# A change to a kernel

A Trainium2 kernel in raw Bass. Each change is traced through the code before it is run; then its result is given, and at the end why.

## The inputs

From the reference program:

~~~python
D_MODEL = 1024
BATCH = 1
SEQ = 512
DEPTH = 2
HEAD_DIM = 64
BLOCK = 128
DIFF_HEADS = 6
DIFF_QK_DIM = HEAD_DIM // 2
DIFF_V_DIM = HEAD_DIM
DIFF_WIDTH = DIFF_HEADS * DIFF_V_DIM
GMLP_GROUPS = 4
GMLP_GROUP_DIM = 64
GMLP_WIDTH = GMLP_GROUPS * GMLP_GROUP_DIM
CHUNK = 128
SWA_HEADS = 6
SWA_KV_HEADS = 2
SWA_GROUP = SWA_HEADS // SWA_KV_HEADS
SWA_WIDTH = SWA_HEADS * HEAD_DIM
WINDOW = 128
MIX_WIDTH = DIFF_WIDTH + GMLP_WIDTH + SWA_WIDTH
IN_SIZES = (DIFF_HEADS * 2 * DIFF_QK_DIM, DIFF_HEADS * 2 * DIFF_QK_DIM, DIFF_WIDTH,
            GMLP_WIDTH, GMLP_WIDTH,
            SWA_WIDTH, SWA_KV_HEADS * HEAD_DIM, SWA_KV_HEADS * HEAD_DIM)
IN_WIDTH = 384 + 384 + 384 + 256 + 256 + 384 + 128 + 128
D_FF = ((-(-8 * D_MODEL // 3) + 255) // 256) * 256
PLE_DIM = 256
N_ATTN_HEADS = DIFF_HEADS + SWA_HEADS
ALIBI_MAX_EXP = 8.0
EPS = 1e-6
NEG_INF = -1e30
RET_HEADS = 4
RET_DK = 128
RET_DV = 128
RET_CHUNK = 128
RET_THETA = 10000.0
DIL_HEADS = 8
DIL_DH = 64
def setup_inputs(seed=0):
    out = dict(first_inputs(seed))
    for name, value in second_inputs(seed + 1).items():
        if name != "x":
            out[name + "_2"] = value
    return out
def setup_inputs(seed=0):
    import zlib
    import numpy as np
    out = dict(_drawn_inputs(seed))
    spreads = {}
    factors = {'lam_q2': 6.723,
     'gmlp_ln_b': 4.587,
     'swa_sinks': 5.18,
     'g_ple_gate': 3.877,
     'ffn_pre_norm_2': 4.539,
     'gla_b_a_2': 5.654,
     'ffn_post_norm_2': 4.741}
    for name, (base, spread) in spreads.items():
        noise = np.random.default_rng([zlib.crc32(name.encode()), seed]).standard_normal(out[name].shape)
        drawn = base * np.exp(spread * noise) if base else spread * noise
        out[name] = __import__('jax').numpy.asarray(drawn.astype(out[name].dtype))
    for name, factor in factors.items():
        out[name] = (out[name] * factor).astype(out[name].dtype)
    return out
~~~

## The kernel

This version passes the check below. Parts that the changes do not touch are left out, as marked.

~~~python
import math
from contextlib import ExitStack
import numpy as np
import concourse.bass as bass
from concourse import mybir
F32 = mybir.dt.float32
F32R = mybir.dt.float32r
I32 = mybir.dt.int32
ACT = mybir.ActivationFunctionType
ALU = mybir.AluOpType
AX = mybir.AxisListType
P = 128
D = 1024
S = 512
# ... lines 15 to 22 left out
PLAIN, PAIRS_ST = 10, 17
BLOCK = UNIT // 2
A11, A12, S1, S3, S2, S4, A22 = range(7)
B11, T1, T2, B21, B22, T3, T4 = range(7)
# ... lines 27 to 50 left out
def linears():
    out = []
    for l in range(LAYERS):
        out += [(f"a_in{l}", 18, 18, 16 if l else 8), (f"a_out{l}", 8, 0, 9), (f"a_ffn_in{l}", PLAIN, PLAIN + PAIRS_ST, 16),
                (f"a_ffn_out{l}", FT, 0, FT), (f"a_ple_up{l}", 2, 0, 0), (f"a_gate{l}", 8, 11, 8)]
    for l in range(LAYERS):
        n, cat = ((28, 8), (25, 8))[l]
        out += [(f"b_pre_in{l}", PLAIN, PLAIN + PAIRS_ST, 8 if l else 16), (f"b_pre_out{l}", FT, 0, FT),
                (f"b_mix_in{l}", n, n, 8), (f"b_mix_out{l}", 8, 0, cat),
                (f"b_post_in{l}", PLAIN, PLAIN + PAIRS_ST, 8), (f"b_post_out{l}", FT, 0, FT)]
# ... lines 61 to 66 left out
    for name, n, banks, moving in linears():
# ... lines 68 to 89 left out
def program(nc, x_in, p_in, weights, cols_in, gmlp_in, dist_in, ident_in, rotary_in,
# ... lines 91 to 93 left out
    with ExitStack() as ctx:
# ... lines 95 to 110 left out
        w_lo, w_sum = sb_shared("w_lo", [P, RING, UNIT], F32, F32R)
# ... lines 112 to 151 left out
        bank = ctx.enter_context(nc.psum_tensor("bank", [P, 8, 512], F32))
        banks = [bank[:, i, :] for i in range(8)]
# ... lines 154 to 207 left out
        st_sum, st_hi, st_lo = sem("st_sum"), sem("st_hi"), sem("st_lo")
        st_prod, st_copy, st_u = sem("st_prod"), sem("st_copy"), sem("st_u")
        form_sum, form_hi, form_lo = sem("form_sum"), sem("form_hi"), sem("form_lo")
        gate_begun = sem("gate_begun")
# ... lines 212 to 264 left out
        FIRST = [sum(a + b for a, b in WORK[:n]) for n in range(len(WORK) + 1)]
        UNIT_SLOT, UNIT_EARLY = {}, {}
        for s in range(9, 18):
            last = 8 * (s - 8) - 1
            UNIT_SLOT[s] = max(n for n in range(SLOTS) if FIRST[n] <= last and sum(WORK[n]))
# ... lines 270 to 308 left out
        PT_ACT = [sum(pt_by_act(q) for q in range(p + 1)) for p in range(PAIRS)]
# ... lines 310 to 330 left out
        B_FIRST = [sum(a + b for a, b in B_WORK[:n]) for n in range(len(B_WORK) + 1)]
# ... lines 332 to 380 left out
            SQUARES[n], SQ[n], USED[n], STEP[n], SUMS[n] = parts, n_sq, n_used, n_step, n_sums
            n_sq += len(parts)
            n_used += len(parts) - (2 if n in TWO_STEPS else 0)
            n_step += 2 if n in TWO_STEPS else 1
            n_sums += 2 if n in TWO_STEPS else n not in DIRECT
        def part(half):
            return slice(0, S) if half is None else HALF[half]
        def blocks(half):
            return range(TB) if half is None else range(2 * half, 2 * half + 2)
        def used(name, i):
            return USED[name] + i - (name in TWO_STEPS and i > KT - 1)
        def sq_at(name, i):
            k, half = SQUARES[name][i]
            return sq[:, k % 4, part(half)]
        def summed_by_pe(name, half):
            if (name, half) == ("final", 1):
                return 3
            return KT - DIRECT.get(name, KT)
        def turned(name, half):
            return (half is not None or name not in DIRECT) and (name, half) != ("final", 1)
        def last_square(name, half):
            return SQUARES[name].index((KT - 1, half))
        GATE_ITEMS = SQUARES["a_ple0"]
        def half_before(l, name):
            return 6 * l + (3 if name == "a_gate" else 0)
        XR, n_xr = {}, 0
        for n in [f"a_{k}{l}" for l in range(LAYERS) for k in ("mix", "ffn", "ple")] + [
                f"b_{k}{l}" for l in range(LAYERS) for k in ("pre", "mix", "post")]:
            XR[n] = n_xr
            n_xr += 16 if n[0] == "a" and n[2] in "mp" or n == "b_post1" else 8
        XIN = {"a_in1": "a_ple0", "b_pre_in0": "a_ple1", "b_pre_in1": "b_post0"}
        for l in range(LAYERS):
            XIN.update({f"a_ffn_in{l}": f"a_mix{l}", f"a_gate{l}": f"a_ffn{l}", f"b_mix_in{l}": f"b_pre{l}",
                        f"b_post_in{l}": f"b_mix{l}"})
        XIN = {k: XR[v] for k, v in XIN.items()}
        FFN = {n: FT * i for i, n in enumerate(("a_ffn_in0", "a_ffn_in1", "b_pre_in0", "b_post_in0", "b_pre_in1",
                                                "b_post_in1"))}
        def ffn_no(name):
            return FFN[name.replace("out", "in")] // FT
        class Pairs:
            def __init__(self, name):
                L, i = lin[name], ffn_no(name)
                self.u0, self.e0, self.i = L.u0, L.e0, i
                self.f0 = FFN[name] + PLAIN // 2
                self.g0 = L.e0 + PLAIN
                self.sum0, self.hi0, self.lo0 = 4 * PAIRS_ST * i, (7 * PAIRS_ST + 4) * i, (7 * PAIRS_ST + 4) * i
                self.prod0, self.copy0, self.u_0 = (7 * PAIRS_ST + 3) * i, 3 * PAIRS_ST * i, PAIRS_ST * i
                self.slot0 = L.u0 + PLAIN
                self.form0 = 7 * i
                self.loads0 = (16 * ((PAIRS_ST + 1) // 2) * i, 16 * (PAIRS_ST // 2) * i)
                m = 4 if name[0] == "a" else 0
                wide = lambda t: t.rearrange("p a (b c) -> p (a b) c", c=S // 2)
                late = [wide(mvl[:, m + j:m + j + 2, :]) for j in (0, 2)]
                self.both = {B21: mvh[:, m:m + 4, :]}
                split = lambda j: mvh[:, m:m + 4, :].rearrange("p k (j c) -> p j k c", j=2)[:, j]
                def homes(y, big, scr):
                    ys = [wide(y[:, 2 * j:2 * j + 2, :]) for j in range(1, 4)]
                    tail = [wide(big[:, FT + 2 * j:FT + 2 * j + 2, :]) for j in range(3)]
                    return {B11: ys[0], T3: ys[1], T1: ys[2], B21: tail[0], B22: tail[1], T2: tail[2],
                            T4: wide(scr[:, 6:8, :])}
                self.full, self.low = homes(y, big, scr), homes(y_r, big_r, scr_r)
                tabs = [tab_r[:, 1024 * j:1024 * (j + 1)].rearrange("p (a c) -> p a c", c=S // 2) for j in range(2)]
                pair = lambda t: t.rearrange("p (s a) (b c) -> p s (a b) c", s=2, c=S // 2)
                self.normal = [pair(y[:, 2:6, :]), pair(big[:, FT:FT + 4, :])]
                self.high = {B11: wide(scr_r[:, 8:10, :]), T1: tabs[0], T2: tabs[1]}
                self.high.update({B21: split(0), B22: late[0], T3: self.low[B21], T4: self.low[B22]})
                self.low.update({B21: split(1), B22: late[1]})
            def block(self, of, form, n=1):
                at = (2 * (self.slot0 % RING) + form) % 8
                return of[:, at // 2:(at + n + 1) // 2, :].rearrange("p a b -> p (a b)")[
                    :, at % 2 * BLOCK:at % 2 * BLOCK + n * BLOCK]
            def hi(self, form, n=1):
                return self.block(w_hi, form, n)
            def lo(self, form, n=1):
                return self.block(w_lo, form, n)
            def sum(self, form, n=1):
                return self.block(w_sum, form, n)
            def raw(self, p, row, half):
                return w_raw[:, (self.slot0 + 2 * (p % 2) + row) % RING, half * BLOCK:(half + 1) * BLOCK]
# ... lines 460 to 468 stand in the diff
                return self.side_bank(p)[:, 0:S // 2] if self.wide(p) else self.side_bank(p)[:, S // 2:S]
            def sides(self, p, part):
                at = 0 if p % 2 else 2
                return bank[:, at:at + 2, part * S // 2:(part + 1) * S // 2]
        def pair_loop(eng, first, last, body):
            with eng.Fori(0, (last - first) // 2) as t:
                for j in range(2):
                    body(t, first + j)
            if (last - first) % 2:
                body(0, last - 1)
        parted = scr[:, 2:4, :]
        fifth = scr[:, 5, :].rearrange("p (a c) -> p a c", c=S // 2)
        DOWN_BEFORE = {"b_mix_in0": "b_pre_out0", "b_mix_in1": "b_pre_out1", "b_pre_in1": "b_post_out0"}
        def hidden_slot(name):
            return 0 if name[0] == "a" else 4
        Z_AT = {(4, 1): (0, 1), (5, 0): (2, 3)}
        EXP_AT, LN_AT, LOG_AT = (5, 0), (6, 0), (6, 0)
        SUM_AT = {(7 + h, 0): h for h in range(GLA_H)}
        KEY_AT = {(8 + h, 1): h for h in range(GLA_H)}
        GV_AT = {(10 + i, 0): i for i in range(8)}
        KV_AT = {(12 + 2 * h, 1): (h, 0) for h in range(GLA_H)}
        KV_AT.update({(13 + 2 * h, 0): (h, 1) for h in range(GLA_H)})
        O_AT = {(13 + 2 * h, 1): (h, 0) for h in range(GLA_H)}
        O_AT.update({(14 + 2 * h, 0): (h, 1) for h in range(GLA_H)})
        STATS_AT = {(14 + 2 * h, 1): h for h in range(GLA_H)}
        NORM_AT = {(15 + 2 * h, 0): h for h in range(GLA_H)}
        TURN_AT = {(18, 1): 0, (20, 1): 1, (22, 1): 2, (24, 0): 3}
        GATED0 = 2 * LAYERS + RET_H
        block = ctx.enter_context(nc.Block())
        @block.sync
        def _(sp):
            def load(u, slot):
                return sp.dma_start(w_raw[:, slot, :], weights[bass.ds(u, 1), :, :].rearrange("u p n -> p (u n)"))
            sp.dma_start(cols[:, :], cols_in).then_inc(cols_loaded, 16)
            for u in range(RING):
                load(u, u).then_inc(w_loaded[u], 16)
                for k in ((0,), (1,), (2, 3), (4, 5, 6, 7))[u]:
                    sp.dma_start(x[:, k, :], x_in[:, k, :]).then_inc(x_loaded[k], 16)
            sp.dma_start(ident[:, :], ident_in).then_inc(consts, 16)
            def plain(c0, c1, w0, after=None):
                for c in range(c0, min(c0 + RING, c1)) if after else ():
                    p = PAIRS_ST - 1 - (PAIRS_ST - 1 - (c - c0) // 2) % 2
                    if (c - c0) % 2:
                        sp.wait_ge(st_lo, after.lo0 + 7 * (p + 1) + 2)
                    else:
                        sp.wait_ge(st_sum, after.sum0 + 4 * (p + 1))
                    load(w0 + c, c % RING).then_inc(w_loaded[c % RING], 16)
                c0 += RING if after else 0
                turns = (c1 - c0) // RING
                if turns:
                    with sp.Fori(0, turns) as t:
                        for j in range(RING):
                            sp.wait_ge(w_lo_ready, t * RING + c0 - RING + j + 1)
                            load(t * RING + w0 + c0 + j, (c0 + j) % RING).then_inc(w_loaded[(c0 + j) % RING], 16)
                for c in range(c0 + turns * RING, c1):
                    sp.wait_ge(w_lo_ready, c - RING + 1)
                    load(w0 + c, c % RING).then_inc(w_loaded[c % RING], 16)
            def pairs(name):
                L, st = lin[name], Pairs(name)
                def load_row(t, p, row):
                    slot = (st.slot0 + 2 * (p % 2) + row) % RING
                    load(t * 4 + L.w0 + PLAIN + 2 * p + row, slot).then_inc(st_loaded[p % 2][row], 16)
                for p in range(2):
                    sp.wait_ge(w_lo_ready, L.u0 + PLAIN - RING + 2 * p + 2)
                    load_row(0, p, 0)
                    load_row(0, p, 1)
                def body(t, p):
                    if p == 2:
                        sp.wait_ge(st_lo, st.lo0 + 5)
                    else:
                        sp.wait_ge(st_sum, t * 8 + st.sum0 + 4 * (p - 1))
                    load_row(t, p, 0)
                    sp.wait_ge(st_lo, t * 14 + st.lo0 + 7 * (p - 1) + {2: 4, 3: 3}.get(p, 2))
                    load_row(t, p, 1)
                body(0, 2)
                body(0, 3)
                pair_loop(sp, 4, PAIRS_ST, body)
            c0, after = RING, None
            for name in [n for n in lin if in_pairs(n)]:
# ... lines 548 to 753 left out
        def _(act):
# ... lines 755 to 873 left out
            def ffn_in(name):
# ... lines 875 to 879 left out
                def form_high(form):
                    order = (B11, T1, T2, T3, B22, B21, T4)
# ... lines 882 to 885 left out
                def high(form, src, more=1):
                    nc.scalar.activation(st.hi(form), src, ACT.Copy).then_inc(st_hi, more)
                def raw_high(t, p, form, row, half, more=1):
                    act.wait_ge(st_loaded[p % 2][row], t * 16 + st.loads0[p % 2] + 16 * (p // 2 + 1))
                    high(form, st.raw(p, row, half), more)
                def sum_high(t, q, form, more=1):
                    act.wait_ge(st_sum, t * 8 + st.sum0 + 4 * q + (S1, S2, S4, S3).index(form) + 1)
                    high(form, st.sum(form), more)
# ... lines 894 to 911 left out
                def period(t, p):
# ... lines 913 to 922 left out
                    if p == 1:
                        silu_pair(t, 0)
                        sum_high(t, 1, S4)
# ... lines 926 to 931 left out
                    if q < PAIRS_ST:
# ... lines 933 to 940 left out
                    if q < PAIRS_ST:
# ... lines 942 to 946 left out
                    if p != 1:
                        raw_high(t, p, A22, 1, 1, 1 if q < PAIRS_ST else 3)
                    if p:
                        sixth_copy(t, p)
                    if q < PAIRS_ST:
                        sum_high(t, q, S2)
                        product_done(t, p, 5)
                        raw_high(t, q, A12, 0, 1)
# ... lines 955 to 957 left out
                    if p:
                        silu_pair(t, p)
                        if q < PAIRS_ST:
                            sum_high(t, q, S4)
                    if q == PAIRS_ST - 1:
# ... lines 963 to 965 left out
                def first_high(form, n, more=1):
                    act.wait_ge(st_sum, st.sum0 + n)
                    high(form, st.sum(form), more)
                for s in range(PLAIN - RING):
# ... lines 970 to 974 left out
                    if s == 5:
                        form_high(T1)
                        form_high(T2)
# ... lines 978 to 984 left out
                first_high(S2, 3, 2)
                raw_high(0, 0, A12, 0, 1)
                first_high(S4, 4)
                act.wait_ge(unit_done, L.u0 + PLAIN)
                form_high(B21)
# ... lines 990 to 992 left out
                pair_loop(act, 2, PAIRS_ST - 2, period)
                period(0, PAIRS_ST - 2)
                period(0, PAIRS_ST - 1)
            def down_high(in_name, i):
                c, st = lin[in_name].u0 + PLAIN + i, Pairs(in_name)
                act.wait_ge(st_prod, st.prod0 + 7 * (PAIRS_ST - 1) + (5, 7, 7, 10)[i])
# ... lines 999 to 1311 left out
        def _(dve):
# ... lines 1313 to 1382 left out
            def enter_halves(name, gain, norm, update, beside):
                L = lin[name]
                low_weights(L.u0 + 1)
                def low(k, half):
                    at = part(half)
                    dve.wait_ge(mv_hi, L.m0 + KT * half + k + 1)
                    nc.vector.scalar_tensor_tensor(out=mvl[:, k, at], in0=x[:, k, at], scalar=col(gain, k),
                                                   in1=mvh[:, k, at].bitcast(F32), op0=ALU.mult,
                                                   op1=ALU.subtract).then_inc(mv_lo, 1)
                for half in range(2):
                    spread_ready(norm, half)
                    for k in range(KT + 1):
# ... lines 1395 to 1398 left out
                        if k:
                            low(k - 1, half)
# ... lines 1401 to 1418 left out
            def enter_mixed(l):
                L, gain, mixed = lin[f"b_post_in{l}"], f"b_post{l}", add_mix(l)
                def low(k):
                    dve.wait_ge(mv_hi, L.m0 + k + 1)
                    nc.vector.scalar_tensor_tensor(out=mvl[:, k, :], in0=x[:, k, :], scalar=col(gain, k),
                                                   in1=mvh[:, k, :].bitcast(F32), op0=ALU.mult,
                                                   op1=ALU.subtract).then_inc(mv_lo, 1)
                for k in range(KT - 1):
                    mixed(k)
                low(0)
                low(1)
                mixed(KT - 1)
                for k in range(2, KT):
                    low(k)
            def ffn_in(name):
# ... lines 1434 to 1448 left out
                        scalar=col(name[:-1].replace("a_ffn_in", "a_pre_ffn").replace("_in", "") + name[-1], k),
                        in1=banks[BCAST][:, :].rearrange("p (a c) -> p a c", c=S // 2), op0=ALU.mult, op1=ALU.mult)
                    if k == 3:
                        last.then_inc(form_sum, 1)
                    if k == KT - 1:
                        last.then_inc(dve_chain, 1)
                        chain.n += 1
                def form_low(form):
                    order = (B11, T1, T2, B21, B22, T3, T4)
                    dve.wait_ge(form_hi, st.form0 + order.index(form) + 1)
                    nc.vector.tensor_tensor(st.low[form], st.full[form], st.high[form].bitcast(F32),
                                            ALU.subtract).then_inc(form_lo, 1)
                def low(form, src, more, n=1):
                    nc.vector.tensor_tensor(st.lo(form, n), src, st.hi(form, n).bitcast(F32),
                                            ALU.subtract).then_inc(st_lo, more)
                def high_ready(t, q, n):
                    dve.wait_ge(st_hi, t * 14 + st.hi0 + 7 * q + n)
                def summed(t, q, form, a, b):
                    nc.vector.tensor_tensor(st.sum(form), a, b, ALU.add).then_inc(st_sum, 1)
                def sum_ready(t, q, n):
                    dve.wait_ge(st_sum, t * 8 + st.sum0 + 4 * q + n)
                def product_done(t, p, n):
                    dve.wait_ge(st_prod, t * 14 + st.prod0 + 7 * p + n)
                def first_sum(t, q):
                    dve.wait_ge(st_loaded[q % 2][1], t * 16 + st.loads0[q % 2] + 16 * (q // 2 + 1))
                    summed(t, q, S1, st.raw(q, 1, 0), st.raw(q, 1, 1))
                def second_sum(t, q):
                    sum_ready(t, q, 1)
                    summed(t, q, S2, st.sum(S1), st.raw(q, 0, 0))
                def fourth_sum(t, q):
                    sum_ready(t, q, 2)
                    summed(t, q, S4, st.sum(S2), st.raw(q, 0, 1))
                def third_sum(t, q):
                    summed(t, q, S3, st.raw(q, 0, 0), st.raw(q, 1, 0))
                def hidden(t, p):
                    product_done(t, p + 1, 3)
                    dve.wait_ge(silu_done, t * 2 + st.f0 + p + 1)
                    dve.wait_ge(st_u, t * 2 + st.u_0 + p + 1)
                    dst = big[:, bass.ds(t * 2 + PLAIN // 2 + p, 1), :].rearrange("p a b -> p (a b)")
                    nc.vector.scalar_tensor_tensor(out=dst, in0=st.chain_bank(p)[:, :], scalar=-1.0,
                                                   in1=g1[:, p % 2, :], op0=ALU.mult,
                                                   op1=ALU.mult).then_inc(hidden_ready, 1)
                def down_low(i):
                    dve.wait_ge(mv_hi, lin[name.replace("in", "out")].m0 + i + 1)
                    at = hidden_slot(name) + i
                    nc.vector.tensor_tensor(mvl[:, at, :], big[:, i, :], mvh[:, at, :].bitcast(F32),
                                            ALU.subtract).then_inc(mv_lo, 1)
                def last_half(t, p):
                    product_done(t, p, 7)
                    chained = st.chain_bank(p)
                    nc.vector.tensor_tensor(chained[:, S // 2:S], chained[:, 0:S // 2], fifth[:, p % 2, :],
                                            ALU.add).then_inc(st_u, 1)
                def period(t, p):
                    q = p + 1
                    more = q < PAIRS_ST
                    if p == 1:
                        high_ready(t, q, 1)
                        low(S3, st.sum(S3), 1)
                    if more:
                        high_ready(t, q, 2)
                        low(A11, st.raw(q, 0, 0), 1)
                        product_done(t, p, 2)
                        first_sum(t, q)
                    else:
                        down_low(0)
                        down_low(1)
                    if p:
                        hidden(t, p - 1)
                        high_ready(t, q, 3 if p == 1 else 4)
                        low(A22, st.raw(p, 1, 1), 1 if more else 2)
                    if more:
                        product_done(t, p, 4)
                        second_sum(t, q)
                        sum_ready(t, q, 2)
                        if p > 1:
                            low(S1, st.sum(S1, 2), 2, 2)
                        elif p:
                            high_ready(t, q, 4)
                            low(S1, st.sum(S1), 1)
# ... lines 1528 to 1543 stand in the diff
                        halves = lambda a: a.rearrange("p (j c) -> p j c", j=2)
# ... lines 1545 to 1551 stand in the diff
                        nc.vector.tensor_tensor(g1[:, p % 2, :], st.side_bank(p)[:, :], parted[:, (p + 1) % 2, :],
                                                ALU.add).then_inc(bank_free, 1)
                        if more:
# ... lines 1555 to 1564 stand in the diff
                    for k in range(KT):
                        normal(k)
                        if k == 1:
                            unit(4)
                    full = st.full
                    dve.wait_ge(dve_chain, chain.n)
                    nc.vector.tensor_tensor(full[T1], full[B11], full[T3], ALU.subtract).then_inc(form_sum, 1)
                    unit(5)
                    dve.wait_ge(form_sum, st.form0 + 2)
                    nc.vector.scalar_tensor_tensor(out=full[T2], in0=full[T1], scalar=-1.0, in1=full[B22], op0=ALU.mult,
                                                   op1=ALU.subtract).then_inc(form_sum, 1)
                    nc.vector.tensor_tensor(full[T3], full[B22], full[T3], ALU.subtract).then_inc(form_sum, 3)
                    dve.wait_ge(form_sum, st.form0 + 3)
                    nc.vector.scalar_tensor_tensor(out=full[T4], in0=full[T2], scalar=-1.0, in1=full[B21], op0=ALU.mult,
                                                   op1=ALU.subtract).then_inc(form_sum, 1)
                    unit(6)
                    form_low(B11)
                    form_low(T1)
                    unit(7)
                    high_ready(0, 0, 2)
                    low(A11, st.raw(0, 0, 0), 2)
                    first_sum(0, 0)
                    third_sum(0, 0)
                    form_low(T2)
                    dve.wait_ge(unit_done, L.u0 + PLAIN - 1)
                    second_sum(0, 0)
                    dve.wait_ge(st_sum, st.sum0 + 3)
                    summed(0, 0, S4, st.sum(S2), st.raw(0, 0, 1))
                    high_ready(0, 0, 4)
                    low(S1, st.sum(S1, 2), 2, 2)
                    unit(8)
                    high_ready(0, 0, 7)
                    low(A12, st.raw(0, 0, 1), 1)
                    high_ready(0, 0, 8)
                    low(S2, st.sum(S2, 2), 2, 2)
                    unit(9)
                    for form in (B21, B22, T3, T4):
                        form_low(form)
                    period(0, 0)
                    period(0, 1)
                    pair_loop(dve, 2, PAIRS_ST - 2, period)
                    period(0, PAIRS_ST - 2)
                    period(0, PAIRS_ST - 1)
                    hidden(0, PAIRS_ST - 1)
                tail()
            def ffn_out(name):
                L, slot0 = lin[name], hidden_slot(name)
                def body(t, s):
                    dve.wait_ge(mv_hi, t * RING + L.m0 + s + 1)
                    src = big[:, bass.ds(t * RING + s, 1), :].rearrange("p a b -> p (a b)")
                    nc.vector.tensor_tensor(mvl[:, slot0 + s % 4, :], src, mvh[:, slot0 + s % 4, :].bitcast(F32),
                                            ALU.subtract).then_inc(mv_lo, 1)
                if name[0] == "a":
                    dve.wait_ge(p_hi, int(name[-1]) + 1)
                    nc.vector.tensor_tensor(mvl[:, 4:6, :], y[:, 0:2, :], mvh[:, 4:6, :].bitcast(F32),
                                            ALU.subtract).then_inc(p_lo, 1)
                for f in range(4, 6):
                    body(0, f)
                with dve.Fori(0, (FT - 6) // RING) as t:
                    for j in range(RING):
                        body(t, 6 + j)
            def window_low(l, b):
                dve.wait_ge(mv_hi, moved(l, f"w{b}") + 1)
                nc.vector.tensor_tensor(window_cat(mvl, b), banks[OUT][:, 0:3 * P].rearrange("p (a b) -> p a b", b=P),
                                        window_cat(mvh, b).bitcast(F32), ALU.subtract).then_inc(mv_lo, 1)
            def mixer_unit(s):
                L, m = lin["b_mix_in0"], B_TILES[s]
                src, i = banks[LIN[s % 4 if s < B_DENSE else s % 2]], s - 4
                dve.wait_ge(unit_done, L.u0 + s + 1)
                if not 0 <= i < 16:
                    nc.vector.tensor_tensor(big[:, m, :], src[:, :], rstd_b[:, :], ALU.mult).then_inc(bank_free, 1)
                    return
                cos, sin, step = (2, 3, 32) if i < 8 else (0, 1, 64)
                dve.wait_ge(tables_scaled, 2 if i < 8 else 4)
                ge(dve, rotated, i - 1)
                for p0 in range(0, P, 2 * step):
                    for a, b in ((p0, p0 + step), (p0 + step, p0)):
                        nc.vector.tensor_tensor(swapped[b:b + step, i % 2, :], src[a:a + step, :],
                                                y[a:a + step, sin, :], ALU.mult)
                nc.vector.tensor_tensor(big[:, m, :], src[:, :], y[:, cos, :], ALU.mult).then_inc(bank_free, 1)
# ... lines 1645 to 2120 left out
        def _(pe):
# ... lines 2122 to 2138 left out
            def wide(name):
                L = lin[name]
                mixed = name.startswith("b_mix_out")
                def body(t, s):
                    slot = (L.u0 + s) % RING
                    pe.wait_ge(w_lo_ready, t * RING + L.u0 + s + 1)
                    bank = mix_bank(int(name[-1]), s) if mixed else banks[LIN[s % 4]]
                    if not mixed:
                        pe.wait_ge(bank_free, t * RING + L.e0 + s - 3)
                    for k in range(8):
                        last = three(bank, slot, k, k, k == 0, k == 7)
                    last.then_inc(unit_done, 1)
                return L, body
# ... lines 2152 to 2188 left out
            def halves(norm, product):
                for half in range(2):
                    for i in range(SPLIT_FROM, KT):
                        for k in range(KT):
                            last = product(i, k, half)
# ... lines 2194 to 2200 left out
            def from_x(name, beside=None, units=None, after=None):
                L, body = wide(name)
# ... lines 2203 to 2270 left out
                        if j == 0:
                            pe.wait_ge(mv_lo, m0 + k + 1)
                        of_x(j, k)
                    if j == 0:
                        sum_squares(name)
                    if j == 2:
                        spread(name)
                done = RING
                if name in SPLIT_PRE:
                    done = RING + 1
                    pe.wait_ge(w_hi_ready, L.u0 + done)
                    pe.wait_ge(bank_free, L.e0 + done - 4)
                    low_last(banks[LIN[RING % 4]], L.u0 + RING, range(KT), True).then_inc(unit_done, 1)
                if in_pairs(name):
                    rest(L, body, done, 1)
                    s = L.n - 1
                    pe.wait_ge(w_lo_ready, L.u0 + s + 1)
                    pe.wait_ge(bank_free, L.e0 + s - 3)
                    for i in range(KT):
                        k = (hidden_slot(name) + i) % KT
                        last = three(banks[LIN[s % 4]], (L.u0 + s) % RING, k, k, i == 0, i == KT - 1)
                        if i == 3:
                            last.then_inc(mv_free, 1)
                    last.then_inc(unit_done, 1)
                    paired_units(name)
                    return
                if beside is None and units is None:
                    rest(L, body, RING)
                    return
                for s in range(RING, units or L.n):
                    if s >= done:
                        body(0, s)
                    if beside is not None:
                        beside(s)
            def paired_units(name):
                L, st = lin[name], Pairs(name)
                def product(t, p, bank, weight, n_hi, n_lo, form, begin, more=1):
                    if p == 0:
                        order = (B11, T1, T2, B21, B22, T3, T4)
                        pe.wait_ge(form_hi, st.form0 + order.index(form) + 1)
                        pe.wait_ge(form_lo, st.form0 + order.index(form) + 1)
                    pe.wait_ge(st_hi, t * 14 + st.hi0 + 7 * p + n_hi)
                    high, low = st.high[form], st.low[form]
                    both = st.both[form] if form in st.both and st.wide(p) else None
                    if both is not None:
                        whole = bank
                    for k in range(4):
                        w = st.hi(weight)[:, k * P:(k + 1) * P]
                        if both is not None:
                            nc.tensor.matmul(whole, w, both[:, k, :], start=(begin and k == 0), stop=False, skip_group_check=True)
                            continue
                        nc.tensor.matmul(bank, w, high[:, k, :], start=(begin and k == 0), stop=False,
                                         skip_group_check=True)
                        nc.tensor.matmul(bank, w, low[:, k, :], start=False, stop=False, skip_group_check=True)
                    pe.wait_ge(st_lo, t * 14 + st.lo0 + 7 * p + n_lo)
                    bank = bank[:, 0:S // 2] if both is not None else bank
                    for k in range(4):
                        w = st.lo(weight)[:, k * P:(k + 1) * P]
                        last = nc.tensor.matmul(bank, w, high[:, k, :], start=False, stop=(k == 3),
                                                skip_group_check=True)
                    last.then_inc(st_prod, more)
                def fourth(t, p, more=1):
                    pe.wait_ge(st_u, t * 2 + st.u_0 + p + 1)
                    product(t, p + 1 if p else 0, st.chain_bank(p)[:, 0:S // 2], A22, 4 if p else 11, (2 if p == PAIRS_ST - 1 else 3) if p else 11, T4,
                            False, more)
                def copied(t, p, n):
                    pe.wait_ge(st_copy, t * 6 + st.copy0 + 3 * p + n)
                def period(t, p):
                    chained, left, right = st.chain_bank(p)[:, 0:S // 2], st.side_bank(p)[:, 0:S // 2], st.right(p)
                    fifth_at, third_at = right, right
                    if st.wide(p):
                        left = st.left_bank(p)[:, :]
                    if p == 1:
                        pe.wait_ge(bank_free, st.g0)
                    elif p:
                        pe.wait_ge(hidden_ready, t * 2 + st.f0 + p - 1)
                        pe.wait_ge(bank_free, t * 2 + st.g0 + p - 1)
                    product(t, p, chained, A11, 2, 1 if p < 2 else 2, B11, True)
                    product(t, p, fifth_at, S1, 3 if p < 2 else 4, 2 if p == 1 else 4, T1, True, 1 if p else 2)
# ... lines 2350 to 2358 stand in the diff
                for p in range(2):
                    period(0, p)
                pair_loop(pe, 2, PAIRS_ST, period)
                down_first(name.replace("in", "out"), lambda: fourth(0, PAIRS_ST - 1, 3))
            def down_first(name, fourth_last):
                L, st, at = lin[name], Pairs(name.replace("out", "in")), hidden_slot(name)
                slot = L.u0 % RING
                def high(n):
                    w = w_hi[:, slot, n * P:(n + 1) * P]
                    nc.tensor.matmul(banks[BACK[n]][:, :], w, mvh[:, at, :], start=True, stop=False)
                    nc.tensor.matmul(banks[BACK[n]][:, :], w, mvl[:, at, :], start=False, stop=False)
                def low(n):
                    return nc.tensor.matmul(banks[BACK[n]][:, :], w_lo[:, slot, n * P:(n + 1) * P], mvh[:, at, :],
                                            start=False, stop=False)
                pe.wait_ge(w_hi_ready, L.u0 + 1)
                pe.wait_ge(mv_lo, L.m0 + 1)
                pe.wait_ge(bank_free, st.g0 + PAIRS_ST - 1)
                high(0)
                high(1)
                pe.wait_ge(w_lo_ready, L.u0 + 1)
                low(0)
                low(1)
                for n in (2, 5):
                    high(n)
                    low(n)
                fourth_last()
                pe.wait_ge(hidden_ready, st.f0 + PAIRS_ST - 1)
                high(3)
                low(3)
                pe.wait_ge(bank_free, L.e0 - 1)
                high(4)
                low(4)
                pe.wait_ge(bank_free, L.e0)
                high(7)
                low(7)
                pe.wait_ge(hidden_ready, st.f0 + PAIRS_ST)
                high(6)
                low(6).then_inc(unit_done, 1)
            def rest(L, body, done, tail=0):
                head = (L.n - tail - done) % RING
                for i in range(done, done + head):
                    body(0, i)
                turns = (L.n - tail - done - head) // RING
                if turns:
                    with pe.Fori(0, turns) as t:
                        for j in range(RING):
                            body(t, done + head + j)
            def last_mixed(l):
                L, i = lin[f"b_mix_out{l}"], KT - 1
                pe.wait_ge(w_lo_ready, L.u0 + i + 1)
                for k in range(KT):
                    last = three(mix_bank(l, i), (L.u0 + i) % RING, k, k, k == 0, k == KT - 1)
                    if k == RING - 1:
                        last.then_inc(mixed_free, 1)
                last.then_inc(unit_done, 1)
            def gla_out():
                L, body = wide("b_mix_out1")
                def of_cat(j, k):
                    last = three(mix_bank(1, j), (L.u0 + j) % RING, k, k, k == 0, k == KT - 1)
                    if k == KT - 1:
                        last.then_inc(unit_done, 1)
                pe.wait_ge(gla_normed, 2 * GLA_H)
                pe.wait_ge(state_ready, 7 * GLA_H)
                for k in range(KT - 3):
                    pe.wait_ge(mv_lo, L.m0 + k + 1)
                    for j in range(min(k, RING)):
                        of_cat(j, k)
                    if k < RING:
                        pe.wait_ge(w_lo_ready, L.u0 + k + 1)
                        for i in range(k + 1):
                            of_cat(k, i)
                for j in range(RING):
                    for k in range(KT - 3, KT):
                        if j == 0:
                            pe.wait_ge(mv_lo, L.m0 + k + 1)
                        of_cat(j, k)
                for i in range(RING, KT - 1):
                    if i == RING:
                        pe.wait_ge(bank_free, lin["b_mix_in1"].e0 + 25)
# ... lines 2438 to 2809 left out
            def attention_tail(l):
# ... lines 2811 to 2818 left out
                def product(i, k, half):
                    if k == 0 and half == 0:
                        pe.wait_ge(w_lo_ready, out.u0 + i + 1)
                    n = i + 3 * half
                    if k == 0 and half:
                        pe.wait_ge(y_scaled, 11 * l + BACK_A.index(BACK_A[n]) + 1)
                    return three(banks[BACK_A[n]], (out.u0 + i) % RING, k, k, k == 0, k == KT - 1, half)
                halves(f"a_out{l}", product)
            def gate_units(l):
                L = lin[f"a_gate{l}"]
                def product(i, k, half):
                    if k == 0 and half == 0:
                        pe.wait_ge(w_lo_ready, L.u0 + i + 1)
                    n = i + 3 * half
                    if k == 0:
                        pe.wait_ge(bank_free, L.e0 + n - 3)
                    return three(banks[LIN[n % 4]], (L.u0 + i) % RING, k, k, k == 0, k == KT - 1, half)
                halves(f"a_ple{l}", product)
# ... lines 2837 to 2973 left out
            for l in range(LAYERS):
                from_x(f"b_pre_in{l}", after=None if l else "a_ple1")
                down(f"b_pre_out{l}")
                if l == 0:
# ... lines 2978 to 2981 left out
                    body = wide("b_mix_out0")[1]
# ... lines 2983 to 3110 left out
~~~

## The check

Each version is built for the chip and then run in the instruction-level simulator with its race detector on. The run must end, and the outputs must be finite and agree with the reference within bounds. A version can fail by a data race, a semaphore race, a deadlock, NaN or inf, wrong values, a read of memory that it has not written, or a refusal by the build. The simulator fills memory that was never written with NaN and refuses most reads of bytes that still belong to an earlier tile.

## Change 1, to the kernel above

~~~diff
--- before.py
+++ after.py
@@ -460,9 +460,9 @@
             def chain_bank(self, p):
                 return banks[4 if p % 2 else 6]
             def side_bank(self, p):
-                return banks[7 if not self.wide(p) else 1 if p % 2 else 3]
+                return banks[(1 if p % 2 else 3) if self.wide(p) else 5 if p % 2 else 7]
             def wide(self, p):
-                return 0 < p < PAIRS_ST - 1
+                return 1 < p < PAIRS_ST - 1
             def left_bank(self, p):
                 return banks[0 if p % 2 else 2]
             def right(self, p):
@@ -1528,16 +1528,18 @@
                         else:
                             high_ready(t, q, 3)
                             low(S1, st.sum(S1), 1)
+                            last_half(t, p)
                             high_ready(t, q, 4)
                             low(A22, st.raw(p, 1, 1), 2)
-                        high_ready(t, q, 6)
-                        low(A12, st.raw(q, 0, 1), 1)
+                            high_ready(t, q, 5)
+                            low(S2, st.sum(S2), 1)
+                        if p:
+                            high_ready(t, q, 6)
+                            low(A12, st.raw(q, 0, 1), 1)
                     else:
                         low(S3, st.sum(S3), 2)
                         down_low(2)
                         down_low(3)
-                    if p == 0:
-                        last_half(t, p)
                     product_done(t, p, 6)
                     dve.wait_ge(st_copy, t * 6 + st.copy0 + 3 * p + 3)
                     if st.wide(p):
@@ -1545,7 +1547,7 @@
                         g, b = halves(g1[:, p % 2, :]), halves(parted[:, (p + 1) % 2, :])
                         nc.vector.tensor_tensor(g, st.sides(p, 0), b, ALU.add).then_inc(gate_begun, 1)
                         fourth_sum(t, q)
-                        dve.wait_ge(gate_begun, t * 2 + (PAIRS_ST - 2) * st.i + p)
+                        dve.wait_ge(gate_begun, t * 2 + (PAIRS_ST - 3) * st.i + p - 1)
                         gate = g1[:, p % 2, 0:S // 2]
                         nc.vector.tensor_tensor(gate, st.left_bank(p)[:, S // 2:S], gate, ALU.add).then_inc(bank_free, 1)
                     else:
@@ -1555,10 +1557,16 @@
                             fourth_sum(t, q)
                     if p:
                         last_half(t, p)
+                    if p == 0:
+                        high_ready(t, q, 6)
+                        low(A12, st.raw(q, 0, 1), 1)
                     if more:
                         third_sum(t, q)
                         high_ready(t, q, 7)
-                        low(S2, st.sum(S2, 2), 2, 2)
+                        if p:
+                            low(S2, st.sum(S2, 2), 2, 2)
+                        else:
+                            low(S4, st.sum(S4), 1)
                 def tail():
                     for s in range(4):
                         unit(s)
@@ -2350,9 +2358,9 @@
                     if p:
                         fourth(t, p - 1)
                     copied(t, p, 1)
-                    product(t, p, chained, S2, 5 if p else 6, 7, T2, False)
+                    product(t, p, chained, S2, 5 if p else 6, 5 if p == 1 else 7, T2, False)
                     copied(t, p, 2)
-                    product(t, p, left, A12, 6 if p else 7, 5, B21, st.wide(p))
+                    product(t, p, left, A12, 6 if p else 7, 6 if p == 1 else 5, B21, st.wide(p))
                     product(t, p, third_at, S4, 7 if p else 8, 7, B22, False)
                     copied(t, p, 3)
                     product(t, p, chained, S3, 8 if p else 4, (4, 8)[p] if p < 2 else 11, T3, False)
~~~

### Trace

1. The diff, hunk by hunk.
 - a) `side_bank`/`wide`: pair 1 leaves the wide set (now 2..15). Its side bank goes from 1 to 5.
 - b) DVE `period`, p == 0: `last_half` moves before the A22 low part, `low(S2, st.sum(S2), 1)` is added behind `high_ready(t, q, 5)`, and A12 becomes `if p`.
 - c) The `gate_begun` wait constant changes.
 - d) DVE `period` end: for p == 0, A12 low comes before `third_sum`, and S4 low replaces the joint S2/S4 low.
 - e) PE: `n_lo` for p == 1 becomes 5 for S2 and 6 for A12.

2. Hunk a, banks. p=0 uses chain 6 and side 7. p=1 uses chain 4 and side 5. p=2 uses chain 6, left 2, side 3. p=16 uses chain 6, side 7. PE at p == 1 waits `bank_free >= st.g0`, which covers the ten plain units, and DVE read `banks[BCAST]` in `normal` before the pairs began. Is bank 5 clean for p=1? S1 goes to `right(1)` = bank 5 columns 256..511 with begin True. The Trainium skill's PSUM page says the first-matmul flag clears the written-bits of the whole 2 KiB bank on the written quadrants. A12 into columns 0..255 with begin `st.wide(1)` = False therefore overwrites, and S4 then accumulates on the right half. That is sound. The values behind BCAST and LIN and the ACT copies are left out.

3. Hunk c. Wide pairs are 2..15, which is 14 = PAIRS_ST-3. At p=2 the wait is 14i+1, at p=3 14i+2, at p=15 14i+14. Each equals the increment just issued. Closed.

4. `st_lo` counts with i=0. The opening gives A11 2, S1/S3 2, A12 1, S2/S4 2, so 7. New period 0: A11(1) 8, S1 9, A22(0) 11, S2 12, A12 13, S4 14. PE at p=1 needs A11 8, S1 9, `fourth(0)` 11, S2 7+5=12, A12 7+6=13, S4 14, S3 15. Period 1 opens with the S3 low, 15. Every wait names the right increment. Period 1 ends at 21.

5. SP against the moved A12 low. `body(0,2)` waits st_lo 5, then 11: rows of pair 0 are finished. `body(0,3)` waits st_sum 8, the `third_sum` of pair 1, issued after the A12 low; then st_lo 17, the A22 low of pair 1. Both hold in queue order.

6. Does the earlier `last_half(0,0)` lock up? It waits st_prod 7. PE's S3 of pair 0 needs st_hi 4, st_lo 4 and the third copy, and the opening already brings st_lo to 7. No printed line makes this depend on the A22 or S2 low. ACT's fifth high of pair 1 is `sum_high(t, q, S2)`, needing st_sum 6, given by `second_sum(0,1)` earlier in the same period. ACT's S4 high comes after `silu_pair(0)`, fed by the p=0 gate that DVE issues before `high_ready(t, q, 7)`. No cycle appears.

7. Are the low blocks free when DVE writes them? S2 needs pair 0's S2 product, and `product_done(t, p, 4)` stands before `second_sum`. S4 and A12 at period end come after `product_done(t, p, 6)`. The PE readers are covered.

8. Is the source block still needed after the new S2 low? The declaration is `w_lo, w_sum = sb_shared("w_lo", [P, RING, UNIT], F32, F32R)`: the same bytes under two names and two dtypes. `sum(form)` and `lo(form)` both go through `block` with the same form index, so `st.lo(S2)` and `st.sum(S2)` name the same bytes. The other waits agree: `second_sum` writes sum S2 only after `product_done(4)`, the moment PE is done with low S2. The low step thus works in place, turning the sum into its residual.

9. Follow S2 of pair 1 in period 0. `second_sum(0,1)` writes S2 = S1 + raw(1,0,0). ACT takes its high part. The new `low(S2, st.sum(S2), 1)` replaces the bytes by S2 - hi(S2). Then come `product_done(6)`, the st_copy wait 3, the gate into `g1[:, 0, :]`, and `fourth_sum(0,1)`, which is `summed(t, q, S4, st.sum(S2), st.raw(q, 0, 1))`. It reads the overwritten block. Before the change the only S2 low in period 0 was the joint one at the period's end, after `fourth_sum`. The opening and every p > 0 also keep `fourth_sum` before the S2 low.

10. Does any wait order the low's write before that read? The low increments only st_lo. `fourth_sum` waits `sum_ready(t, q, 2)`, st_sum 6, reached by `second_sum` already. st_prod 6 of pair 0 needs st_lo no higher than 7, so it does not carry count 12. st_copy 3 of pair 0 precedes PE's seventh product, and `last_half` waited for that before the S2 low was even issued. Nothing passed by DVE between the two covers st_lo 12.

11. Does queue position suffice? The Trainium skill's VectorE page says the drain does not make a same-engine read after write safe, though one intervening operation removed the stale read in its measurement, and the gate add stands between here. The kernel itself does not lean on that: for the wide gate it waits on `gate_begun` across an intervening `fourth_sum`, both DVE. The new write and read have no such wait, so a detector that orders by semaphores sees an unordered write and read of the S2 block.

12. Consequence for values on a chip: S4 of pair 1 becomes residual + raw(1,0,1), missing nearly all of S2. ACT's high and the S4 product take it, so hidden tiles of pair 1 are wrong but finite, in all six pair-form layers. No ordering would repair them.

13. Weighing. Banks, flags, counts and loads close, and no deadlock shows. The S2 block is overwritten in place before its last DVE reader, on every schedule. The unordered access happens at the first FFN's period 0, before any output is compared, so a data race is the forecast.

Verdict before the run: it fails with a data race (chance of passing: 4 in 100).

### Result

The version failed with a data race.

~~~text
RaceCondition: Single-core race (core 0)
READ(w_lo_as_51) without proper synchronization with prior op WRITE(w_lo) which is DVE instruction #467, but this READ is only synchronized with DVE instructions through #463.
Prior Instruction I-7870 : DVE TensorTensor wait:S[st_hi]>=12 out=[dt.float32r@w_lo_set+2048:[[4096, 128], [1, 512]]] in=[dt.float32@w_lo_as_51_set+2048:[[4096, 128], [1, 512]], dt.float32@w_hi_set+2048:[[4096, 128], [1, 512]]] op=AluOpType.subtract  update:S[st_lo]++1
Current Instruction I-7875 : DVE TensorTensor wait:S[st_sum]>=6 out=[dt.float32@w_lo_as_51_set+2560:[[4096, 128], [1, 512]]] in=[dt.float32@w_lo_as_51_set+2048:[[4096, 128], [1, 512]], dt.float32@w_raw_set+2560:[[4096, 128], [1, 512]]] op=AluOpType.add  update:S[st_sum]++1
~~~

## Trying a fix

Steps 9 and 10 found it: I-7870, the `st_lo` low with `st_hi` 12, overwrites `w_lo` at +2048, pair 1's S2 sum; I-7875, `fourth_sum` behind `st_sum` 6, reads it. A repair can put that low after `fourth_sum`, behind its count 7.

~~~diff
--- before.py
+++ after.py
@@ -1532,6 +1532,4 @@
                             high_ready(t, q, 4)
                             low(A22, st.raw(p, 1, 1), 2)
-                            high_ready(t, q, 5)
-                            low(S2, st.sum(S2), 1)
                         if p:
                             high_ready(t, q, 6)
@@ -1559,4 +1557,7 @@
                         last_half(t, p)
                     if p == 0:
+                        high_ready(t, q, 5)
+                        sum_ready(t, q, 3)
+                        low(S2, st.sum(S2), 1)
                         high_ready(t, q, 6)
                         low(A12, st.raw(q, 0, 1), 1)
~~~

`fourth_sum` now reads the whole S2, and `sum_ready(t, q, 3)` orders the overwrite after that read. The low order stays A22, S2, A12, S4, so `st_lo` still reaches 11, 12, 13 and 14, as PE expects. PE's S2 product of pair 1 now waits for pair 0's gate, which needs only pair 0's products and copies, so no cycle shows. The left-out ACT copies, with pair 1 no longer wide, are the main risk. Chance of passing: 82 in 100.

The patched version passed the check.

The run confirms that `low(S2, st.sum(S2), 1)` after `fourth_sum`, with `sum_ready(t, q, 3)` between, closes the race with sound values; the patched version was not run on a chip. This is a cure. It gives up the change's S2 low before pair 0's gate. `fourth_sum` could instead move ahead of that low, since `last_half` has already waited `st_prod` 7, so the S4 block is free. `sum_ready(t, q, 3)` or an explicit drain in front of the low would then order it after that read. No run tested `high_ready(t, q, 5)` or `sum_ready` alone.

## Why change 1 failed

The deciding rule comes from the code: the sum and its low part share bytes, so the sum's last reader must finish before the in-place low. Before the change the joint low at the period's end waited `high_ready(t, q, 7)`. ACT's S4 high, which it counts, itself waits for `fourth_sum`. A chip would be harmed (not run): even in perfect queue order, S4 would be built from the residual S2 - hi(S2).

The trace in hindsight. The forecast was right, by the real cause. Steps 8 to 10 decided it. The message also answers step 11's doubt whether the detector accepts queue order across the gate add: it does not.

One statement is false. Step 12: "No ordering would repair them". The patched version repairs the values by ordering, with `fourth_sum` and `sum_ready(t, q, 3)` before the S2 low. A wait placed between the low and the later read would fail to help.

The wrong values that step 12 foresaw are absent from the patched version. Its bank 5, `gate_begun` constant and PE counts, left as the change set them, passed the check, in line with steps 2 to 4. Step 2 left the LIN and BCAST bank numbers and the ACT copies open, since those lines are left out.

To carry over. When a change moves a step that writes its result over its own source through a second name, list every remaining reader of the old value, on the same engine too. Each such read must be ordered before the overwrite, by a wait on its own count or on a later count that implies it, or by an explicit drain.
